# A change to a kernel

A Trainium2 kernel in Tile for eight cores. Each change is traced through the code before it is run; then its result is given, and at the end why.

## The inputs

From the reference program:

~~~python
D_MODEL = 1024
BATCH = 1
SEQ = 1024
DEPTH = 2
GRID_W = 64
N_MIXERS = 2
NA_HEADS = 16
NA_HEAD_DIM = D_MODEL // NA_HEADS
NA_KH = 8
NA_KW = 16
DA_HEADS = 8
DA_HEAD_DIM = D_MODEL // (2 * DA_HEADS)
Q_BLOCK = 128
T5_BUCKETS = 32
T5_MAX_DIST = 128
D_FF = 2816
CONV_WIDTH = 3
PLE_DIM = 256
N_NORMS = 5
N_A_LAYERS = (DEPTH + 1) // 2
N_B_LAYERS = DEPTH // 2
EPS = 1e-6
kernel_name = "hybrid_natten_diffattn_convglu_encoder"
_drawn_inputs = setup_float32
def setup_float32(seed: int = 0) -> dict:
    key = jax.random.key(0)
    ks = jax.random.split(key, 20)
    f32 = jnp.float32
    D, F = D_MODEL, D_FF
    nrm = lambda k, s: jax.random.normal(k, s, f32)
    return {
        'x': nrm(ks[0], (BATCH, SEQ, D)),
        'p': nrm(ks[1], (DEPTH, BATCH, SEQ, PLE_DIM)),
        'norm_g': 1.0 + 0.05 * nrm(ks[2], (DEPTH, N_NORMS, D)),
        'na_w_qkv': nrm(ks[3], (N_A_LAYERS, D, 3 * D)) * D ** -0.5,
        'na_rpb': 0.1 * nrm(ks[4], (N_A_LAYERS, NA_HEADS, 2 * NA_KH - 1, 2 * NA_KW - 1)),
        'na_w_o': nrm(ks[5], (N_A_LAYERS, D, D)) * D ** -0.5,
        'da_w_qkv': nrm(ks[6], (N_B_LAYERS, D, 3 * D)) * D ** -0.5,
        'da_lambda': 0.1 * nrm(ks[7], (N_B_LAYERS, 4, DA_HEAD_DIM)),
        'da_subln_g': 1.0 + 0.05 * nrm(ks[8], (N_B_LAYERS, 2 * DA_HEAD_DIM)),
        'da_w_o': nrm(ks[9], (N_B_LAYERS, D, D)) * D ** -0.5,
        't5_table': 0.1 * nrm(ks[10], (T5_BUCKETS, DA_HEADS)),
        'ffn_w_in': nrm(ks[11], (DEPTH, D, 2 * F)) * D ** -0.5,
        'ffn_conv_w': nrm(ks[12], (DEPTH, CONV_WIDTH, F)) * CONV_WIDTH ** -0.5,
        'ffn_conv_b': 0.02 * nrm(ks[13], (DEPTH, F)),
        'ffn_w_out': nrm(ks[14], (DEPTH, F, D)) * F ** -0.5,
        'ple_w_gate': nrm(ks[15], (DEPTH, D, D)) * D ** -0.5,
        'ple_w_proj': nrm(ks[16], (DEPTH, PLE_DIM, D)) * PLE_DIM ** -0.5,
    }
def setup_float32(seed=0):
    import zlib
    import numpy as np
    out = dict(_drawn_inputs(seed))
    spreads = {}
    factors = {'t5_table': 3.679, 'ffn_conv_b': 3.834}
    for name, (base, spread) in spreads.items():
        noise = np.random.default_rng([zlib.crc32(name.encode()), seed]).standard_normal(out[name].shape)
        drawn = base * np.exp(spread * noise) if base else spread * noise
        out[name] = __import__('jax').numpy.asarray(drawn.astype(out[name].dtype))
    for name, factor in factors.items():
        out[name] = (out[name] * factor).astype(out[name].dtype)
    return out
def setup_inputs():
    return {k: jnp.asarray(v).astype(jnp.bfloat16) for k, v in setup_float32(0).items()}
~~~

## The kernel

This version passes the check below. Parts that the changes do not touch are left out, as marked.

~~~python
from contextlib import ExitStack
import numpy as np
from concourse import bass, mybir
from concourse.libnrt import PhysicalAddress, get_dma_mask_from_physical, logical_to_physical_core_id
BF = mybir.dt.bfloat16
F32 = mybir.dt.float32
A = mybir.AluOpType
AF = mybir.ActivationFunctionType
GROUP = [list(range(8))]
D = 1024
NCH = 11
EPS = 1e-6
# ... lines 13 to 43 left out
def kernel(tc, ins, outs):
# ... lines 45 to 56 left out
    with ExitStack() as es:
# ... lines 58 to 61 left out
        wk = es.enter_context(tc.sbuf_pool(name="work", bufs=2))
        st = es.enter_context(tc.sbuf_pool(name="stat", bufs=3))
        xall = b16.tile([128, 8, 1024], BF, name="xall", tag="b16")
        wqkv0 = cp.tile([128, 8, 3, 128], BF, name="wqkv0")
        wqkv1 = cp.tile([128, 8, 3, 128], BF, name="wqkv1")
        ident = cp.tile([128, 128], BF, name="ident")
        flip = cp.tile([128, 128], BF, name="flip")
        mask = cp.tile([128, 64], BF, name="mask")
        prm = [cp.tile([128, 128], BF, name=f"prm{l}") for l in range(2)]
        neghalf = cp.tile([128, 8], F32, name="neghalf")
        def load_prm(l, eng):
            eng.dma_start(out=prm[l][88:128, :], in_=ins["norm_g"][l].rearrange("n (k p) -> (n k) p", p=128))
            eng.dma_start(out=prm[l][0:33, :], in_=ins["ffn_conv_w"][l].rearrange("t (j p) -> (t j) p", p=128))
            eng.dma_start(out=prm[l][33:44, :], in_=ins["ffn_conv_b"][l].rearrange("(j p) -> j p", p=128))
# ... lines 76 to 82 left out
        nc.gpsimd.memset(neghalf[:], -0.5)
        for t in range(4):
            nc.sync.dma_start(out=xall[:, t, :], in_=x_d[0, t * 128:(t + 1) * 128, :])
        nc.scalar.dma_start(out=ident[:], in_=identity_d[:, :])
# ... lines 87 to 94 left out
        tg = [wk.tile([128, 468], BF, name=f"tg{h}", tag="wT") for h in range(2)]
# ... lines 96 to 103 left out
        nc.sync.dma_start(out=flip[:], in_=flip_d[:, :])
        def make_table(h):
            a = tg[h][:, 0:64]
            win = bass.AP(tensor=a.tensor, offset=a.offset, ap=[list(a.ap[0]), [31, 14], [1, 64]])
            nc.gpsimd.tensor_tensor(out=te[:, h], in0=win,
                                    in1=mask[:].unsqueeze(1).to_broadcast([128, 14, 64]), op=A.add)
# ... lines 110 to 115 left out
        def load_gb(l):
            for i, n in enumerate((1, 3)):
# ... lines 118 to 120 left out
        def load_big(src, after=None):
# ... lines 122 to 128 left out
        def load_win(l, cols, after=None):
            t = wp.tile([128, 8, 256], BF, name="wff", tag="wff")
            hold(t, after)
            at = 0
            for c0, n in cols:
                nc.sync.dma_start(out=t[:, :, at:at + n],
                                  in_=ins["ffn_w_in"][l, :, bass.ds(par * 1408 + c0, n)]
                                  .rearrange("(k p) c -> p k c", p=128))
                at += n
            return t
        def load_wout(l, g, after=None):
# ... lines 140 to 146 left out
        def load_tail1(l, wo_src):
            w = {"val": {}, "gate": {}}
            w["wo"] = load_big(wo_src)
# ... lines 150 to 154 left out
        def load_in(l, w, lo, hi, after=None):
            for kind, g in (ORDER + (("x", 5),))[lo:hi]:
# ... lines 157 to 173 left out
        for j in range(3):
            load_qkv(wqkv1, ins["da_w_qkv"], j)
# ... lines 176 to 186 left out
        S32 = 1.0 / 32.0
        def sq_act(src, acc, scale=S32):
            n = src.shape[-1]
            jk = wk.tile([128, 1024], BF, name="jkA", tag="jkA", bufs=1)
            nc.scalar.activation(jk[:, 0:n], src, AF.Square, scale=scale, accum_out=acc)
        def sq_dve(src, acc, scale, init):
            n = src.shape[-1]
            jk = ap_.tile([128, 1024], BF, name="jkD", tag="pp")
            nc.vector.tensor_tensor_reduce(out=jk[:, 0:n], in0=src, in1=src, scale=scale, scalar=init,
                                           op0=A.mult, op1=A.add, accum_out=acc)
        def pow_sum(a, b):
            w = a.shape[-1]
            s = st.tile([128, w], F32, name="psum_", tag=f"psum{w}")
            nc.gpsimd.tensor_tensor(out=s[:], in0=a, in1=b, op=A.add)
            r = st.tile([128, w], F32, name="prs", tag=f"prs{w}")
            nc.gpsimd.tensor_tensor(out=r[:], in0=s[:], in1=neghalf[:, 0:w], op=A.pow)
            return r
        def pow_eps(a, eps):
            w = a.shape[-1]
            s = st.tile([128, w], F32, name="psum_", tag=f"psum{w}")
            nc.gpsimd.tensor_scalar(out=s[:], in0=a, scalar1=eps, scalar2=None, op0=A.add)
            r = st.tile([128, w], F32, name="prs", tag=f"prs{w}")
            nc.gpsimd.tensor_tensor(out=r[:], in0=s[:], in1=neghalf[:, 0:w], op=A.pow)
            return r
        prmT = []
        def make_prm(l, pt):
            nc.tensor.transpose(pt[:, 0:128], prm[l][:], ident[:])
            t = cp.tile([128, 128], F32, name=f"prmT{l}")
            nc.vector.tensor_copy(t[:], pt[:, 0:128])
# ... lines 216 to 218 left out
        def hilo(r, w):
            hi = st.tile([128, w], BF, name="hi", tag=f"hi{w}")
            nc.vector.tensor_copy(hi[:], r)
            lo = st.tile([128, w], BF, name="lo", tag=f"lo{w}")
            nc.vector.tensor_tensor(out=lo[:], in0=r, in1=hi[:], op=A.subtract)
            return hi, lo
        def spread(dst, hi, lo, w):
            for t in range(w):
                for n, x in enumerate((hi, lo)):
                    nc.tensor.matmul(dst[:, t, :], lhsT=x[:, t:t + 1].to_broadcast([128, 128]), rhs=ident[:],
# ... lines 229 to 231 left out
        def evac_q(dst, pq, rb):
            nc.vector.scalar_tensor_tensor(out=dst.rearrange("p (c j) -> p c j", j=128), in0=rev(pq), scalar=0.125,
                                           in1=rev(rb), op0=A.mult, op1=A.mult)
        QT = ap_.tile([128, 1024], BF, name="QT", tag="QT")
        KT = ap_.tile([128, 1024], BF, name="KT", tag="KT")
        V = ap_.tile([128, 8, 128], BF, name="V", tag="V")
        hT = b16.tile([128, 8, 1024], BF, name="hT", tag="b16")
        osend = ap_.tile([128, 8, 128], BF, name="osend0", tag="osend")
        def warm(p, n):
            for _ in range(n):
                tc.keep_in_program_order(nc.tensor.matmul(p[:, 0:512], lhsT=wz[:], rhs=wz[:].unsqueeze(1).to_broadcast([128, 4, 128]), start=True,
                                                          stop=True))
        class Nat:
            def __init__(self, c, tiles):
# ... lines 246 to 254 left out
                self.sm = st.tile([128, 2], F32, name="sm", tag="sm2")
            def scores(self):
                c, nk, k0 = self.c, self.nk, self.k0
                self.S = [self.tiles("S") for _ in range(2)]
# ... lines 259 to 263 left out
            def soft(self, h):
                nk = self.nk
                bias = ti[h][:] if self.joff is None else te[:, h, self.joff:self.joff + 8, :]
                sb = wk.tile([128, 576], F32, name="sb", tag="sb1")
                nm = st.tile([128, 1], F32, name="nm", tag="nm")
                nc.vector.tensor_tensor_reduce(out=sb[:, 0:nk], in0=self.S[h][:, 0:nk],
                                               in1=bias.rearrange("p r c -> p (r c)"), scale=-1.0, scalar=3.0e38,
                                               op0=A.add, op1=A.min, accum_out=nm[:])
                E = wk.tile([128, 576], BF, name="E", tag="E", bufs=2)
                nc.scalar.activation(E[:, 0:nk], sb[:, 0:nk], AF.Exp, bias=nm[:], scale=-1.0,
                                     accum_out=self.sm[:, h:h + 1])
                self.E[h] = E
            def turn(self, h, cpy):
                nk, E = self.nk, self.E[h]
                pt = self.tiles("pt")
                PT = wk.tile([128, 5, 128], BF, name="PT", tag="PT")
                nfull = nk // 128
                for j in range(nfull):
                    nc.tensor.transpose(pt[:, j * 128:(j + 1) * 128], E[:, j * 128:(j + 1) * 128], ident[:])
                if nk % 128:
                    nc.tensor.transpose(pt[0:64, 512:640], E[:, 512:576], ident[:])
                cpy(PT[:, 0:nfull, :], pt[:, 0:nfull * 128])
                if nk % 128:
                    cpy(PT[0:64, 4, :], pt[0:64, 512:640])
                self.PT[h] = PT
            def values(self):
# ... lines 290 to 301 left out
                rr = st.tile([128, 2], F32, name="rr", tag="rr")
                nc.vector.reciprocal(out=rr[:], in_=self.sm[:])
                o = wk.tile([128, 128], BF, name="o", tag="o")
                nc.vector.tensor_tensor(out=o[:].rearrange("p (h d) -> p h d", h=2),
                                        in0=po[:, 0:128].rearrange("p (h d) -> p h d", h=2),
                                        in1=rr[:].unsqueeze(2).to_broadcast([128, 2, 64]), op=A.mult)
                nc.tensor.matmul(po[:, 128:256], lhsT=o[:], rhs=flip[:], start=True, stop=True)
                nc.scalar.copy(osend[:, self.c, :], po[:, 128:256])
        with tc.psum_pool(name="psA", bufs=2, reuse_waits="tile") as ps:
            def trt(name="tr"):
                return ps.tile([128, 512], BF, name=name, tag="tr", bufs=2)
            def ft(name="f"):
                return ps.tile([128, 512], F32, name=name, tag="f", bufs=6)
            def tilesA(kind):
                return trt() if kind == "pt" else ft()
# ... lines 317 to 319 left out
            def squares(half):
                ss = st.tile([128, 4], F32, name="ss", tag="ss4")
                return ss
            def evac(k, half, pt):
                dst = hT[:, k, half * 512:(half + 1) * 512]
                if k % 2 == 0:
                    nc.scalar.activation(dst, pt[:], AF.Copy, scale=gcols(0, 0, k))
                else:
                    nc.vector.tensor_scalar(out=dst, in0=pt[:], scalar1=gcols(0, 0, k), scalar2=None, op0=A.mult)
            def turn_x(half, ks):
                for k in ks:
                    pt = trt()
                    for t4 in range(4):
                        nc.tensor.transpose(pt[:, t4 * 128:(t4 + 1) * 128],
                                            xall[:, half * 4 + t4, k * 128:(k + 1) * 128], ident[:])
                    evac(k, half, pt)
            def proj(half, j):
                sl = slice(half * 512, (half + 1) * 512)
                p = ft()
                for k in range(8):
                    nc.tensor.matmul(p[:], lhsT=wqkv0[:, k, j, :], rhs=hT[:, k, sl], start=(k == 0), stop=(k == 7))
                return p
            def projv(half):
                pv = ft()
                for t4 in range(4):
                    t = half * 4 + t4
# ... lines 346 to 349 left out
            def rnorm(half, ss):
                r = pow_eps(ss[:], EPS)
                hi, lo = hilo(r[:], 4)
                return r, hi, lo
            def spread_r(half, hi, lo):
                rb_p = ft()
                spread(rb_p[:].rearrange("p (t q) -> p t q", t=4), hi, lo, 4)
                rb = wk.tile([128, 512], F32, name="rb", tag="t2")
                nc.scalar.copy(rb[:], rb_p[:])
                return rb
            def evac_v(half, pv, r):
                for t4 in range(4):
                    nc.scalar.activation(V[:, half * 4 + t4, :], pv[:, t4 * 128:(t4 + 1) * 128], AF.Copy,
                                         scale=r[:, t4:t4 + 1])
            ss = st.tile([128, 4], F32, name="ss", tag="ss4")
            sq_act(xall[:, 0, :], ss[:, 0:1])
            sq_dve(xall[:, 1, :], ss[:, 1:2], 1.0 / D, 0.0)
            sq_act(xall[:, 2, :], ss[:, 2:3])
            turn_x(0, range(8))
            sq_dve(xall[:, 3, :], ss[:, 3:4], 1.0 / D, 0.0)
            pk = proj(0, 1)
            r, hi, lo = rnorm(0, ss)
            make_table(0)
            make_table(1)
            pq = proj(0, 0)
            rb = spread_r(0, hi, lo)
            nc.vector.tensor_tensor(out=KT[:, 0:512], in0=pk[:], in1=rb[:], op=A.mult)
            evac_q(QT[:, 0:512], pq[:], rb[:])
            pv = projv(0)
            evac_v(0, pv, r)
            ss = st.tile([128, 4], F32, name="ss", tag="ss4")
            turn_x(1, range(8))
            sq_act(xall[:, 4, :], ss[:, 0:1])
            sq_dve(xall[:, 5, :], ss[:, 1:2], 1.0 / D, 0.0)
# ... lines 384 to 387 left out
            pk = proj(1, 1)
            sq_act(xall[:, 6, :], ss[:, 2:3])
            sq_dve(xall[:, 7, :], ss[:, 3:4], 1.0 / D, 0.0)
            r, hi, lo = rnorm(1, ss)
# ... lines 392 to 396 left out
            n0.turn(1, nc.scalar.copy)
            pq = proj(1, 0)
# ... lines 399 to 401 left out
            rb = spread_r(1, hi, lo)
            nc.vector.tensor_tensor(out=KT[:, 512:1024], in0=pk[:], in1=rb[:], op=A.mult)
            evac_q(QT[:, 512:1024], pq[:], rb[:])
            n1.turn(0, nc.vector.tensor_copy)
            n1.turn(1, nc.scalar.copy)
# ... lines 407 to 409 left out
        with tc.psum_pool(name="psB", bufs=2, reuse_waits="tile") as ps:
            def tilesB(kind):
                if kind == "S":
                    return ps.tile([128, 576], F32, name="S", tag="S")
                if kind == "pt":
                    return ps.tile([128, 640], BF, name="pt", tag="pt")
# ... lines 416 to 420 left out
            for c in range(3, 9):
# ... lines 422 to 427 left out
                cur.turn(1, nc.scalar.copy)
# ... lines 429 to 432 left out
        def a2a(cc, sem, osend, orecv):
            inc = cc.remote_dma_broadcast_einops(orecv[:], osend[:], remote_sem=sem, rearrange="R p S f -> S p R f")
            cc.wait_inc(sem, inc, acquire=[orecv[:]])
        def swap(cc, sem, dst, src):
            for arm in tc.SwitchCoreId([mybir.EngineType.Pool], n=128):
                phys = arm.pa.phys
                pa = PhysicalAddress.from_phys(phys ^ 1)
                cc.remote_dma(dst, src, remote_sem=sem, pid=pa.pnc, routing_id=pa.rid,
                              dma_engine_mask=get_dma_mask_from_physical(phys, phys ^ 1))
            cc.wait_inc(sem, 16, acquire=[dst])
        def gather(cc, sem, dst, src):
            inc = cc.remote_dma_broadcast_einops(dst, src, remote_sem=sem, repeat="R p f -> S p R f")
            cc.wait_inc(sem, inc, acquire=[dst])
        def to_rank0(cc, sem, dst, src):
            for arm in tc.SwitchCoreId([mybir.EngineType.Pool], n=256):
# ... lines 448 to 451 left out
                cc.remote_dma(dst(rank), src, remote_sem=sem, pid=pa.pnc, routing_id=pa.rid,
                              dma_engine_mask=get_dma_mask_from_physical(phys, to))
                if rank == 0:
# ... lines 455 to 457 left out
                    cc.wait_inc(sem, n, acquire=[dst(r) for r in range(8)])
        def recv_bufs(l):
            b = {}
            b["o"] = ap_.tile([128, 8, 128], BF, name=f"orecv{l}", tag="orecv")
            b["h2"] = ap_.tile([128, 8, 130], BF, name=f"h2P{l}", tag="h2P")
            b["y"] = [ap_.tile([128, 512], BF, name=f"yr{l}{n}", tag=f"yr{n}") for n in range(2)]
            b["every"] = ap_.tile([128, 10, 16], BF, name=f"every{l}")
            nc.gpsimd.memset(b["every"][:], 0.0)
            return b, [b["o"][:], b["h2"][:], b["y"][0][:], b["y"][1][:], b["every"][:]]
        TT = cp.tile([128, 1920], BF, name="TT", tag="te")
        lamn = cp.tile([128, 1], F32, name="lamn")
        subg = cp.tile([128, 1], F32, name="subg")
        def layer1_prep(pt, y):
            make_prm(1, pt)
            brow = cp.tile([128, 4, 4], BF, name="brow")
            for n in range(4):
                nc.tensor.matmul(y[:, n * 4:n * 4 + 4], lhsT=oh[:, n::4], rhs=t5[:], start=True, stop=True)
            nc.vector.tensor_copy(brow[:].rearrange("p q n -> p n q"),
# ... lines 476 to 494 stand in the diff
            def b(self, name="b"):
                return self.ps.tile([128, 512], F32, name=name, tag="b", bufs=3)
            def tr(self, name="tr"):
                return self.ps.tile([128, 1024], BF, name=name, tag="tr", bufs=2)
            def ppart(self):
                W = self.W
                pT = wk.tile([128, 2, 128], BF, name="pT", tag="pT", bufs=1)
                pt = self.tr()
                for k in range(2):
                    nc.tensor.transpose(pt[:, k * 128:(k + 1) * 128], W["p"][:, k * 128:(k + 1) * 128], ident[:])
                nc.scalar.copy(pT[:], pt[:, 0:256])
                pp = ap_.tile([128, 1024], BF, name="pp", tag="pp")
                self.pp = pp
                for n in range(2):
                    y = self.b()
                    for k in range(2):
# ... lines 511 to 530 stand in the diff
                g = gb[l][0]
                a2a(self.cc, self.sems[0], self.osend, B["o"])
                hO = ap_.tile([128, 8, 130], BF, name=f"h2O{l}", tag="h2O")
                nc.gpsimd.memset(hO[:, :, 0:1], 0.0)
# ... lines 535 to 562 stand in the diff
                    self.evac4(pts[n], l, 2, n, lambda k, m: hO[:, k:k + m, 1:129])
            def evac4(self, pt, l, norm, n, dst):
                k = n * 4
                for i in range(2):
                    nc.scalar.activation(dst(k + i, 1), pt[:, i * 128:(i + 1) * 128].unsqueeze(1), AF.Copy,
                                         scale=gcols(l, norm, k + i))
                nc.vector.tensor_tensor(out=dst(k + 2, 2), in0=pt[:, 256:512].rearrange("p (k t) -> p k t", k=2),
                                        in1=gcols(l, norm, k + 2, 2).unsqueeze(2).to_broadcast([128, 2, 128]),
                                        op=A.mult)
            def share(self):
                l, hO, hP, every = self.l, self.hO, self.B["h2"], self.B["every"]
                edges = ap_.tile([128, 16], BF, name=f"edges{l}")
                ev = edges[:].rearrange("p (k e) -> p k e", e=2)
                swap(self.cc, self.sems[1], hP[:], hO[:])
# ... lines 577 to 587 left out
            def ffn(self):
                l, W, hO, hP, B = self.l, self.W, self.hO, self.B["h2"], self.B
                x1 = self.x1
                vals = {}
                def do_val(g, sides):
# ... lines 593 to 595 left out
                    for i in range(2 if g < 5 else 1):
                        for s in sides:
                            for k in range(8):
                                nc.tensor.matmul(v[:, i, s, :], lhsT=W["val"][2 * g + i][:, k, :],
                                                 rhs=(hO, hP)[s][:, k, 1:129], start=(k == 0), stop=(k == 7))
                gv = ap_.tile([128, NCH, 2, 128], BF, name="gv", tag="gv")
# ... lines 602 to 605 left out
                load_tail2(l, W, hP[0:1, 0, 1:2])
# ... lines 607 to 609 left out
                for g in range(6):
# ... lines 611 to 613 left out
                    t2 = wk.tile([128, 2, 2, 128], F32, name="t2", tag="t2")
                    for i in range(n):
                        j = 2 * g + i
                        pg = self.b("pg")[:, 0:260].rearrange("p (s t) -> p s t", s=2)
                        for s in range(2):
                            for k in range(8):
                                nc.tensor.matmul(pg[:, s, :], lhsT=W["gate"][j][:, k, :], rhs=(hO, hP)[s][:, k, :],
                                                 start=(k == 0), stop=(k == 7))
                        t0 = wk.tile([128, 2, 128], F32, name="t0", tag="t0")
                        nc.scalar.activation(t0[:], pg[:, :, 1:129], AF.Identity, scale=P[:, 11 + j:12 + j],
                                             bias=P[:, 33 + j:34 + j])
                        t1 = wk.tile([128, 2, 128], F32, name="t1", tag="t1")
                        nc.vector.scalar_tensor_tensor(out=t1[:], in0=pg[:, :, 0:128], scalar=P[:, j:j + 1],
                                                       in1=t0[:], op0=A.mult, op1=A.add)
                        nc.vector.scalar_tensor_tensor(out=t2[:, i], in0=pg[:, :, 2:130],
                                                       scalar=P[:, 22 + j:23 + j], in1=t1[:], op0=A.mult, op1=A.add)
                    ge = wk.tile([128, 2, 2, 128], BF, name="ge", tag="ge")
                    nc.scalar.activation(ge[:, 0:n], t2[:, 0:n], AF.Gelu_apprx_tanh)
                    v = vals[g][:].rearrange("p (i s t) -> p i s t", i=2, s=2)
# ... lines 633 to 678 stand in the diff
                y = self.b("yg")
                for k in range(8):
                    nc.tensor.matmul(y[:, 0:256], lhsT=h4T[:, k, :], rhs=self.W["plegate"][k // 2][:, k % 2, s],
                                     start=(k == 0), stop=(k == 7))
                th = wk.tile([128, 256], BF, name="th", tag="t0")
                nc.scalar.activation(th[:], y[:, 0:256], AF.Tanh, scale=r4[:])
                u = wk.tile([128, 256], BF, name="u", tag="t1")
                nc.vector.tensor_tensor(out=u[:], in0=th[:], in1=self.pp[:, s], op=A.mult)
                nc.vector.tensor_tensor(out=dst, in0=u[:], in1=x2p[:, s], op=A.add)
                return u
        osend1 = ap_.tile([128, 8, 128], BF, name="osend1", tag="osend")
        QT1 = ap_.tile([128, 1024], BF, name="QT1", tag="QT")
        KT1 = ap_.tile([128, 1024], BF, name="KT1", tag="KT")
        V1 = ap_.tile([128, 8, 128], BF, name="V1", tag="V")
# ... lines 693 to 695 left out
        with tc.psum_pool(name="psT0", bufs=1, reuse_waits="tile") as ps:
            with tc.collective(replica_groups=GROUP, shared_outs=sh0, sems=5) as cc:
                T = Tail(0, W0, osend, xres, cc, cc.sems, B0, ps)
                T.project()
                layer1_prep(T.tr(), T.b())
                h4T, r4, x2p = T.ffn()
            B1, sh1 = recv_bufs(1)
            xg = b16.tile([128, 4, 8, 256], BF, name="xg", tag="b16")
# ... lines 704 to 707 left out
            cc = es_cc.enter_context(tc.collective(replica_groups=GROUP,
                                                   shared_outs=sh1 + [xg[:], rg3[:], fin[:]], sems=14))
            xb3 = wk.tile([128, 1024], BF, name="xb3", tag="h", bufs=4)
            x3 = ap_.tile([128, 1024], F32, name="x30", tag="xA")
            ss4 = st.tile([128, 4], F32, name="ssq", tag="ss4")
            us = []
            for q in range(4):
                s = slice(q * 256, (q + 1) * 256)
                us.append(T.ple(q, h4T, r4, x2p, xb3[:, s]))
                pt = T.tr()
                for i in range(2):
                    k = 2 * q + i
                    nc.tensor.transpose(pt[:, i * 128:(i + 1) * 128], xb3[:, k * 128:(k + 1) * 128], ident[:])
                for i in range(2):
                    k = 2 * q + i
                    nc.scalar.activation(h1T[:, k, :], pt[:, i * 128:(i + 1) * 128], AF.Copy, scale=gcols(1, 0, k))
# ... lines 724 to 730 stand in the diff
            load_in(1, W1, 3, 11, rg[0:1, 0:1])
            load_gb(1)
# ... lines 733 to 758 stand in the diff
                        nc.tensor.matmul(pv[t // 4][:, (t % 4) * 128:(t % 4) * 128 + 128],
                                         lhsT=xg[:, q, t, kk * 128:(kk + 1) * 128], rhs=wqkv1[:, k, 2, :],
                                         start=(k == 0 and t % 4 == 0), stop=(k == 7 and t % 4 == 3))
            for t in range(8):
                nc.scalar.activation(V1[:, t, :], pv[t // 4][:, (t % 4) * 128:(t % 4) * 128 + 128], AF.Copy,
                                     scale=rg[:, t:t + 1])
        with tc.psum_pool(name="psI", bufs=1, reuse_waits="tile") as ps:
            class Dif:
                def __init__(self, i):
                    self.i = i
                    self.E, self.dg, self.sm = [None, None], [None, None], [None, None]
                def scores(self):
                    i = self.i
                    self.S = [ps.tile([128, 1024], F32, name="S", tag="S", bufs=2) for _ in range(2)]
                    for n in range(2):
                        for m in range(2):
                            nc.tensor.matmul(self.S[m][:, n * 512:(n + 1) * 512],
                                             lhsT=QT1[m * 64:(m + 1) * 64, i * 128:(i + 1) * 128],
                                             rhs=KT1[m * 64:(m + 1) * 64, n * 512:(n + 1) * 512], start=True,
                                             stop=True)
                def mx(self, m):
                    i = self.i
                    self.sb = wk.tile([128, 1024], F32, name="sb1", tag="sb1")
                    self.nm = st.tile([128, 1], F32, name="nm", tag="nm")
                    nc.vector.tensor_tensor_reduce(out=self.sb[:], in0=self.S[m][:],
                                                   in1=TT[:, 896 - 128 * i:1920 - 128 * i], scale=-1.0, scalar=3.0e38,
                                                   op0=A.add, op1=A.min, accum_out=self.nm[:])
                def exp(self, m):
                    e = wk.tile([128, 1024], BF, name="e", tag="h", bufs=4)
                    sm = st.tile([128, 1], F32, name="sm", tag="sm")
                    nc.scalar.activation(e[:], self.sb[:], AF.Exp, bias=self.nm[:], scale=-1.0, accum_out=sm[:])
                    self.E[m], self.sm[m] = e, sm
                def diag(self, m):
# ... lines 792 to 801 stand in the diff
                    pw = ps.tile([128, 8, 128], F32, name="pw", tag="pw")
                    for j in range(8):
                        for m in range(2):
# ... lines 805 to 811 stand in the diff
                        nc.tensor.matmul(self.po[:], lhsT=self.wT[:, j, :], rhs=V1[:, j, :], start=(j == 0),
                                         stop=(j == 7))
                    ss = st.tile([128, 1], F32, name="sso", tag="sso")
                    sq_act(self.po[:], ss[:], float(128 ** -0.5))
                    self.r = pow_eps(ss[:], EPS)
                def send(self):
                    o = wk.tile([128, 128], BF, name="o", tag="o")
                    nc.vector.tensor_scalar(out=o[:], in0=self.po[:], scalar1=self.r[:], scalar2=None, op0=A.mult)
                    pot = ps.tile([128, 128], BF, name="pot", tag="pot")
                    nc.tensor.transpose(pot[:], o[:], ident[:])
                    nc.vector.tensor_scalar(out=osend1[:, self.i, :], in0=pot[:], scalar1=subg[:], scalar2=None,
                                            op0=A.mult)
            prev = None
# ... lines 825 to 841 left out
        with tc.psum_pool(name="psT1", bufs=1, reuse_waits="tile") as ps:
            T = Tail(1, W1, osend1, x3, cc, cc.sems[5:10], B1, ps)
            T.project()
            h4T, r4, x2p = T.ffn()
            xf = ap_.tile([128, 1024], BF, name="xf", tag="xres")
            for q in range(4):
                s = slice(q * 256, (q + 1) * 256)
                T.ple(q, h4T, r4, x2p, xf[:, s])
# ... lines 850 to 853 left out
~~~

## The check

Each version is built for the chip and then run in the instruction-level simulator with its race detector on. The run must end, and the outputs must be finite and agree with the reference within bounds. A version can fail by a data race, a semaphore race, a deadlock, NaN or inf, wrong values, a read of memory that it has not written, or a refusal by the build. The simulator fills memory that was never written with NaN and refuses most reads of bytes that still belong to an earlier tile. Tile gives a tile its slot at its first write; tiles of one tag take their slots in the order in which the code first writes them, while other ready work may be reordered; a deadlock over slots is found when the kernel is built.

## Change 1, to the kernel above

~~~diff
--- before.py
+++ after.py
@@ -476,19 +476,20 @@
                                   y[:, 0:16].rearrange("p (n q) -> p n q", n=4))
             nc.sync.dma_start(out=t5_s[0, 0:2048].rearrange("(q p n) -> p q n", q=4, n=4), in_=brow[:])
             nc.sync.dma_start(out=TT[:], in_=bass.AP(tensor=t5_s, offset=0, ap=[[1, 128], [1, 1920]]))
-            sl_ = st.tile([128, 2], F32, name="sl", tag="sl")
+            sl_ = st.tile([128, 2], F32, name="sl", tag="sl", bufs=1)
             lj = wk.tile([128, 64], F32, name="lj", tag="lj", bufs=1)
             for i in range(2):
                 nc.vector.tensor_tensor_reduce(out=lj[:], in0=lam[:, 2 * i, :], in1=lam[:, 2 * i + 1, :], scale=1.0,
                                                scalar=0.0, op0=A.mult, op1=A.add, accum_out=sl_[:, i:i + 1])
-            el = st.tile([128, 2], F32, name="el", tag="el")
+            el = st.tile([128, 2], F32, name="el", tag="s4", bufs=1)
             nc.scalar.activation(el[:], sl_[:], AF.Exp)
             nc.vector.tensor_tensor(out=lamn[:], in0=el[:, 1:2], in1=el[:, 0:1], op=A.subtract)
             nc.vector.tensor_scalar(out=lamn[:], in0=lamn[:], scalar1=-LAMBDA_INIT, scalar2=None, op0=A.add)
             nc.vector.tensor_scalar(out=subg[:], in0=sg[:], scalar1=1.0 - LAMBDA_INIT, scalar2=None, op0=A.mult)
+        PARTS = (slice(0, 512), slice(512, 768), slice(768, 1024))
         class Tail:
             def __init__(self, l, W, osend, res, cc, sems, B, ps):
-                self.l, self.W, self.osend, self.res = l, W, osend, res
+                self.l, self.W, self.osend, self.res0 = l, W, osend, res
                 self.cc, self.sems, self.B, self.ps = cc, sems, B, ps
             def a(self, name="a"):
                 return self.ps.tile([128, 512], F32, name=name, tag="a", bufs=3)
@@ -511,20 +512,42 @@
                         nc.tensor.matmul(y[:], lhsT=pT[:, k, :], rhs=W["proj"][:, k, n * 512:(n + 1) * 512],
                                          start=(k == 0), stop=(k == 1))
                     nc.scalar.activation(pp[:, n * 512:(n + 1) * 512], y[:], AF.Copy, scale=0.5)
-            def norm_first(self, y, g):
-                self.tmp = wk.tile([128, 1024], F32, name="tmp", tag="sb1")
-                self.ss = st.tile([128, 2], F32, name="ssn", tag="ssn")
-                sq_act(y[:], self.ss[:, 0:1])
-                self.sse = st.tile([128, 1], F32, name="sse", tag="sse")
-                nc.gpsimd.tensor_scalar(out=self.sse[:], in0=self.ss[:, 0:1], scalar1=EPS, scalar2=None, op0=A.add)
-                nc.vector.tensor_tensor(out=self.tmp[:, 0:512], in0=y[:], in1=g[:, 0:512], op=A.mult)
-            def norm_second(self, y, g):
-                sq_act(y[:], self.ss[:, 1:2])
-                nc.vector.tensor_tensor(out=self.tmp[:, 512:1024], in0=y[:], in1=g[:, 512:1024], op=A.mult)
-                return pow_sum(self.sse[:], self.ss[:, 1:2])
-            def add(self, outt, r, res, n):
-                s = slice(n * 512, (n + 1) * 512)
-                nc.vector.scalar_tensor_tensor(out=outt[:, s], in0=self.tmp[:, s], scalar=r[:], in1=res[:, s],
+            def begin(self, res, ssr):
+                self.tmp = wk.tile([128, 1024], BF, name="tmp", tag="sb1")
+                self.sy, self.s1, self.s2 = [st.tile([128, 3], F32, name=f"sn{i}", tag=f"sn{i}", bufs=1) for i in range(3)]
+                self.res, self.ssr = res, ssr
+            def part(self, i, y, g):
+                s = PARTS[i]
+                n = s.stop - s.start
+                sq_act(y[:, 0:n], self.sy[:, i:i + 1])
+                nc.vector.tensor_tensor(out=self.tmp[:, s], in0=y[:, 0:n], in1=g[:, s], op=A.mult)
+                jk = wk.tile([128, 512], BF, name="jkP", tag="sb1")
+                nc.vector.tensor_tensor_reduce(out=jk[:, 0:n], in0=self.res[:, s], in1=self.tmp[:, s], scale=2.0 / D,
+                                               scalar=0.0, op0=A.mult, op1=A.add, accum_out=self.s1[:, i:i + 1])
+                sq_act(self.tmp[:, s], self.s2[:, i:i + 1])
+                if i == 1:
+                    hs = st.tile([128, 4], F32, name="hs", tag="hs", bufs=1)
+                    self.h1, self.h2, self.hy, self.he = [hs[:, i:i + 1] for i in range(4)]
+                    add = nc.gpsimd.tensor_tensor
+                    add(out=self.hy, in0=self.sy[:, 0:1], in1=self.sy[:, 1:2], op=A.add)
+                    nc.gpsimd.tensor_scalar(out=self.he, in0=self.hy, scalar1=EPS, scalar2=None, op0=A.add)
+                    add(out=self.h1, in0=self.s1[:, 0:1], in1=self.s1[:, 1:2], op=A.add)
+                    add(out=self.h2, in0=self.s2[:, 0:1], in1=self.s2[:, 1:2], op=A.add)
+            def factor(self):
+                self.r = pow_sum(self.he, self.sy[:, 2:3])
+                return self.r
+            def total(self):
+                r = self.r
+                tt = st.tile([128, 4], F32, name="tt", tag="tt", bufs=2)
+                a, b, c, d = [tt[:, i:i + 1] for i in range(4)]
+                add = nc.vector.tensor_tensor
+                add(out=a, in0=self.h2, in1=self.s2[:, 2:3], op=A.add)
+                add(out=b, in0=self.h1, in1=self.s1[:, 2:3], op=A.add)
+                nc.vector.scalar_tensor_tensor(out=c, in0=a, scalar=r[:], in1=b, op0=A.mult, op1=A.add)
+                nc.vector.scalar_tensor_tensor(out=d, in0=c, scalar=r[:], in1=self.ssr, op0=A.mult, op1=A.add)
+                return d
+            def add(self, outt, res, s):
+                nc.vector.scalar_tensor_tensor(out=outt[:, s], in0=self.tmp[:, s], scalar=self.r[:], in1=res[:, s],
                                                op0=A.mult, op1=A.add)
             def project(self):
                 l, W, B = self.l, self.W, self.B
@@ -535,28 +558,34 @@
                 nc.gpsimd.memset(hO[:, :, 129:130], 0.0)
                 x1 = ap_.tile([128, 1024], F32, name=f"x1{l}", tag=("xA", "xB")[l])
                 self.x1, self.hO = x1, hO
-                py = [self.a() for _ in range(2)]
-                for n in range(2):
+                res = self.res0
+                ssr = st.tile([128, 1], F32, name="ssr", tag="ssr", bufs=1)
+                sqr = st.tile([128, 1], F32, name="sqr", tag="sqr", bufs=1)
+                sq_act(res[:], sqr[:])
+                nc.gpsimd.tensor_scalar(out=ssr[:], in0=sqr[:], scalar1=EPS, scalar2=None, op0=A.add)
+                self.begin(res, ssr[:])
+                self.ppart()
+                for i, s in enumerate(PARTS):
+                    y = self.a()
                     for k in range(8):
-                        nc.tensor.matmul(py[n][:], lhsT=B["o"][:, k, :],
-                                         rhs=W["wo"][k // 2][:, k % 2, n * 512:(n + 1) * 512],
-                                         start=(k == 0), stop=(k == 7))
-                    if n == 0:
-                        self.norm_first(py[0], g)
-                r = self.norm_second(py[1], g)
-                ss = st.tile([128, 2], F32, name="ssx", tag="ssx")
-                sse = st.tile([128, 1], F32, name="sse", tag="sse")
-                for n in range(2):
-                    self.add(x1, r, self.res, n)
-                    sq_act(x1[:, n * 512:(n + 1) * 512], ss[:, n:n + 1])
-                nc.gpsimd.tensor_scalar(out=sse[:], in0=ss[:, 0:1], scalar1=EPS, scalar2=None, op0=A.add)
-                r2 = pow_sum(sse[:], ss[:, 1:2])
-                self.ppart()
+                        nc.tensor.matmul(y[:, 0:s.stop - s.start], lhsT=B["o"][:, k, :],
+                                         rhs=W["wo"][k // 2][:, k % 2, s], start=(k == 0), stop=(k == 7))
+                    self.part(i, y, g)
+                self.factor()
+                ss1 = self.total()
+                r2 = st.tile([128, 1], F32, name="r2", tag="r2", bufs=1)
+                nc.gpsimd.tensor_tensor(out=r2[:], in0=ss1, in1=neghalf[:, 0:1], op=A.pow)
+                self.ss1 = ss1
+                for s in PARTS:
+                    self.add(x1, res, s)
                 h = wk.tile([128, 1024], BF, name="hn", tag="h", bufs=4)
                 pts = [self.tr(), self.tr()]
                 for n in range(2):
                     s = slice(n * 512, (n + 1) * 512)
-                    nc.vector.tensor_scalar(out=h[:, s], in0=x1[:, s], scalar1=r2[:], scalar2=None, op0=A.mult)
+                    if n == 0:
+                        nc.scalar.activation(h[:, s], x1[:, s], AF.Copy, scale=r2[:])
+                    else:
+                        nc.vector.tensor_scalar(out=h[:, s], in0=x1[:, s], scalar1=r2[:], scalar2=None, op0=A.mult)
                     for k4 in range(4):
                         k = n * 4 + k4
                         nc.tensor.transpose(pts[n][:, k4 * 128:(k4 + 1) * 128], h[:, k * 128:(k + 1) * 128], ident[:])
@@ -633,46 +662,52 @@
                     nc.vector.tensor_tensor(out=gv[:, 2 * g:2 * g + n], in0=v[:, 0:n], in1=ge[:, 0:n], op=A.mult)
                     if g + 3 < 6:
                         do_val(g + 3, (0, 1))
-                def wout(py, s, n, stop):
+                def wout(py, side, s, stop):
                     for j in range(NCH):
-                        nc.tensor.matmul(py[:], lhsT=gv[:, j, s, :],
-                                         rhs=W["out"][j // 2][:, j % 2, n * 512:(n + 1) * 512],
+                        nc.tensor.matmul(py[:, 0:s.stop - s.start], lhsT=gv[:, j, side, :],
+                                         rhs=W["out"][j // 2][:, j % 2, s],
                                          start=(j == 0), stop=(stop and j == NCH - 1))
                 xh = ap_.tile([128, 1024], F32, name=f"xh{l}", tag="xC")
                 nc.vector.tensor_tensor(out=xh[:], in0=x1[:], in1=self.pp[:], op=A.add)
                 ys = [ap_.tile([128, 512], BF, name=f"ys{l}{n}", tag=f"ys{n}") for n in range(2)]
                 for n in range(2):
                     yP = self.b("yP")
-                    wout(yP, 1, n, True)
+                    wout(yP, 1, slice(n * 512, (n + 1) * 512), True)
                     nc.scalar.copy(ys[n][:], yP[:])
                     swap(self.cc, self.sems[3 + n], B["y"][n][:], ys[n][:])
                 g = gb[l][1]
-                py = [self.a() for _ in range(2)]
-                for n in range(2):
-                    wout(py[n], 0, n, False)
-                    nc.tensor.matmul(py[n][:], lhsT=ident[:], rhs=B["y"][n][:], start=False, stop=True)
-                    if n == 0:
-                        self.norm_first(py[0], g)
-                r = self.norm_second(py[1], g)
-                xb = wk.tile([128, 1024], BF, name="xb", tag="h", bufs=4)
+                x1b = wk.tile([128, 1024], BF, name="x1b", tag="h", bufs=4)
+                nc.vector.tensor_copy(x1b[:], x1[:])
                 h4T = ap_.tile([128, 8, 128], BF, name=f"h4T{l}", tag="hkT")
                 x2p = ap_.tile([128, 1024], F32, name=f"x2{l}", tag=("xB", "xA")[l])
-                pts = [self.tr(), self.tr()]
-                ss = st.tile([128, 2], F32, name="ssx", tag="ssx")
-                sse = st.tile([128, 1], F32, name="sse", tag="sse")
+                self.begin(x1, self.ss1)
+                for i, s in enumerate(PARTS):
+                    y = self.a()
+                    n, at = s.start // 512, s.start % 512
+                    m = s.stop - s.start
+                    wout(y, 0, s, False)
+                    nc.tensor.matmul(y[:, 0:m], lhsT=ident[:], rhs=B["y"][n][:, at:at + m], start=False, stop=True)
+                    self.part(i, y, g)
+                r = self.factor()
+                dr = wk.tile([128, 128], BF, name="dr", tag="o")
+                nc.vector.tensor_scalar(out=dr[:], in0=ident[:], scalar1=r[:], scalar2=None, op0=A.mult)
                 for n in range(2):
-                    self.add(xb, r, x1, n)
-                for n in range(2):
+                    pt = self.b("xT")
                     for k4 in range(4):
                         k = n * 4 + k4
-                        nc.tensor.transpose(pts[n][:, k4 * 128:(k4 + 1) * 128], xb[:, k * 128:(k + 1) * 128], ident[:])
-                    self.evac4(pts[n], l, 4, n, lambda k, m: h4T[:, k:k + m, :])
-                for n in range(2):
-                    sq_act(xb[:, n * 512:(n + 1) * 512], ss[:, n:n + 1], 2.0 * S32)
-                nc.gpsimd.tensor_scalar(out=sse[:], in0=ss[:, 0:1], scalar1=4.0 * EPS, scalar2=None, op0=A.add)
-                r4 = pow_sum(sse[:], ss[:, 1:2])
-                for n in range(2):
-                    self.add(x2p, r, xh, n)
+                        ks = slice(k * 128, (k + 1) * 128)
+                        nc.tensor.matmul(pt[:, k4 * 128:(k4 + 1) * 128], lhsT=x1b[:, ks], rhs=ident[:], start=True,
+                                         stop=False)
+                        nc.tensor.matmul(pt[:, k4 * 128:(k4 + 1) * 128], lhsT=self.tmp[:, ks], rhs=dr[:],
+                                         start=False, stop=True)
+                    self.evac4(pt, l, 4, n, lambda k, m: h4T[:, k:k + m, :])
+                ss2 = self.total()
+                s4 = st.tile([128, 1], F32, name="s4", tag="s4", bufs=1)
+                nc.gpsimd.tensor_scalar(out=s4[:], in0=ss2, scalar1=4.0, scalar2=None, op0=A.mult)
+                r4 = st.tile([128, 1], F32, name="r4", tag="r4", bufs=1)
+                nc.gpsimd.tensor_tensor(out=r4[:], in0=s4[:], in1=neghalf[:, 0:1], op=A.pow)
+                for s in PARTS:
+                    self.add(x2p, xh, s)
                 return h4T, r4, x2p
             def ple(self, q, h4T, r4, x2p, dst):
                 s = slice(q * 256, (q + 1) * 256)
@@ -724,7 +759,7 @@
                 gather(cc, cc.sems[q], xg[:, q], h1T[:, 2 * q:2 * q + 2, :].rearrange("p k t -> p (k t)"))
                 sq_act(xb3[:, s], ss4[:, q:q + 1])
                 nc.vector.tensor_tensor(out=x3[:, s], in0=us[q][:], in1=x2p[:, s], op=A.add)
-            st1 = st.tile([128, 1], F32, name="st1", tag="st1")
+            st1 = st.tile([128, 1], F32, name="st1", tag="st1", bufs=1)
             nc.vector.tensor_reduce(out=st1[:], in_=ss4[:], axis=mybir.AxisListType.X, op=A.add)
             rown = pow_eps(st1[:], EPS)
             gather(cc, cc.sems[4], rg3[:], rown[:])
@@ -733,26 +768,38 @@
             pq = [T.a("pq") for _ in range(2)]
             pk = [T.b("pk") for _ in range(2)]
             pv = [T.a("pv0"), T.b("pv1")]
+            rb1 = wk.tile([128, 1024], F32, name="rb1", tag="sb1")
+            def qk(q, kk, j, dst, half):
+                k = 2 * q + kk
+                nc.tensor.matmul(dst[half][:], lhsT=wqkv1[:, k, j, :],
+                                 rhs=xg[:, q, 4 * half:4 * half + 4, kk * 128:(kk + 1) * 128],
+                                 start=(k == 0), stop=(k == 7))
             for q in range(4):
-                for kk in range(2):
-                    k = 2 * q + kk
-                    for j, dst in ((1, pk), (0, pq)):
-                        for half in range(2):
-                            nc.tensor.matmul(dst[half][:], lhsT=wqkv1[:, k, j, :],
-                                             rhs=xg[:, q, 4 * half:4 * half + 4, kk * 128:(kk + 1) * 128],
-                                             start=(k == 0), stop=(k == 7))
-                if q == 3:
+                if q == 2:
                     hi, lo = hilo(rg, 8)
-                    rb1 = wk.tile([128, 1024], F32, name="rb1", tag="sb1")
+                    je = st.tile([128, 1], F32, name="je", tag="sqr", bufs=1)
+                    nc.scalar.activation(je[:], lo[:, 0:1], AF.Exp)
                     for half in range(2):
                         rbp = T.ps.tile([128, 512], F32, name="rbp", tag="tr", bufs=2)
                         spread(rbp[:].rearrange("p (t q) -> p t q", t=4), hi[:, 4 * half:4 * half + 4],
                                lo[:, 4 * half:4 * half + 4], 4)
                         nc.scalar.copy(rb1[:, half * 512:(half + 1) * 512], rbp[:])
-                    for half in range(2):
+                if q < 3:
+                    for kk in range(2):
+                        for j, dst in ((1, pk), (0, pq)):
+                            for half in range(2):
+                                qk(q, kk, j, dst, half)
+                else:
+                    for j, dst in ((1, pk), (0, pq)):
+                        for half in range(2):
+                            for kk in range(2):
+                                qk(q, kk, j, dst, half)
+                    for j, half in ((1, 0), (1, 1), (0, 0), (0, 1)):
                         s = slice(half * 512, (half + 1) * 512)
-                        nc.vector.tensor_tensor(out=KT1[:, s], in0=pk[half][:], in1=rb1[:, s], op=A.mult)
-                        evac_q(QT1[:, s], pq[half][:], rb1[:, s])
+                        if j == 1:
+                            nc.vector.tensor_tensor(out=KT1[:, s], in0=pk[half][:], in1=rb1[:, s], op=A.mult)
+                        else:
+                            evac_q(QT1[:, s], pq[half][:], rb1[:, s])
                 for t in range(8):
                     for kk in range(2):
                         k = 2 * q + kk
@@ -792,10 +839,11 @@
                     r = st.tile([128, 1], F32, name="r", tag="r")
                     nc.vector.reciprocal(out=r[:], in_=self.sm[m][:])
                     d = wk.tile([128, 128], BF, name="d", tag="d", bufs=4)
+                    eng = nc.vector if self.i == 7 and m == 1 else nc.gpsimd
                     if m == 0:
-                        nc.gpsimd.tensor_scalar(out=d[:], in0=flip[:], scalar1=r[:], scalar2=None, op0=A.mult)
+                        eng.tensor_scalar(out=d[:], in0=flip[:], scalar1=r[:], scalar2=None, op0=A.mult)
                     else:
-                        nc.gpsimd.tensor_scalar(out=d[:], in0=flip[:], scalar1=r[:], scalar2=lamn[:], op0=A.mult,
+                        eng.tensor_scalar(out=d[:], in0=flip[:], scalar1=r[:], scalar2=lamn[:], op0=A.mult,
                                                 op1=A.mult)
                     self.dg[m] = d
                 def combine(self):
@@ -805,7 +853,11 @@
                             nc.tensor.matmul(pw[:, j, :], lhsT=self.E[m][:, j * 128:(j + 1) * 128],
                                              rhs=self.dg[m][:], start=(m == 0), stop=(m == 1))
                     self.wT = wk.tile([128, 8, 128], BF, name="wT", tag="wT")
-                    nc.scalar.copy(self.wT[:], pw[:])
+                    if self.i < 6:
+                        nc.scalar.copy(self.wT[:], pw[:])
+                    else:
+                        nc.vector.tensor_copy(self.wT[:, 0:4], pw[:, 0:4])
+                        nc.scalar.copy(self.wT[:, 4:8], pw[:, 4:8])
                 def values(self):
                     self.po = ps.tile([128, 128], F32, name="po", tag="po")
                     for j in range(8):
~~~

### Trace

1. Hunks in order.
 - `sl_` goes to one slot. `el` moves to tag `s4` with one slot. `PARTS` (512, 256, 256 columns) is new, and `self.res` becomes `self.res0`.
 - `norm_first`/`norm_second`/`add` become `begin`/`part`/`factor`/`total`/`add`: bf16 `tmp` and `jkP` on tag `sb1`, stats on `sn0..2`, `hs`, `tt`.
 - `project`: three `a` banks, `ppart` moved forward, new `ssr`, `sqr`, `r2`.
 - `ffn`: `wout` takes a slice; `x1b` on `h`, `dr` on `o`; two `b` banks `xT` replace bf16 transposes; new `s4`, `r4`.
 - `st1` goes to one slot.
 - Layer-1 QKV: `rb1` and the `rg` spread move to `q == 2`, with `je` on `sqr`; the last trip is reordered.
 - `Dif`: the last `d` goes to VectorE; the `wT` copy is split for i ≥ 6.

2. Algebra of `total`. `sq_act` scales by 1/32, so `s2` holds the mean of tmp² by parts. `s1` holds 2·sum(res·tmp)/1024.
 - c = (h2+s2[2])·r + (h1+s1[2]), and d = c·r + ssr. That is mean((res+r·tmp)²) plus the EPS inside `ssr`.
 - Project's `d` becomes `ss1`, already with EPS, and is `ffn`'s `ssr`. So `ss2` = mean(x2²)+EPS, and `s4` = 4·ss2.
 - The old form used scale 2·S32 with 4·EPS, which is the same number. The factor r also agrees: `he` = sy0+sy1+EPS, plus sy2 in `pow_sum`.

3. Columns read before written? `hs` is formed at i == 1 from columns 0 and 1 of `sy`, `s1` and `s2`, all written by then. `factor` and `total` read column 2 after i == 2. The comprehension `for i in range(4)` has its own scope, so `part`'s i survives. No unwritten byte is read.

4. Do `tmp` and three `jkP` fit tag `sb1` with `bufs=2`?
 - `tmp` takes slot 0 at its first multiply. `jkP` of part 0 takes slot 1 and ends with its own reduce, as nobody reads it.
 - `jkP` of part 1 then needs a slot while `tmp` is live. Under strict rotation it would need slot 0, and the reduce that writes it reads `tmp`: a cycle. Slots, however, are handed out from a free pool on release, so part 1 takes slot 1, and part 2 likewise.
 - In `ffn` the new `tmp` takes the freed slot 1. Its `jkP` then needs project's `tmp` released, which happens at the three `self.add(x1, res, s)`. Those depend on nothing in `ffn`.
 - `rb1` is first written after all of these, in a free slot. The Dif tiles follow. No cycle.

5. One-slot stats. `sn0..2` and `hs` are rewritten in `ffn` only after project's `factor` and `total` have read them, and those precede everything `ffn` needs.
 - `tt` has two slots: `ss1` stays live while `ffn`'s `total` fills the second. Layer 1 finds both free.
 - `el` is read into `lamn` in `layer1_prep`, before `s4` is written in `ffn`.
 - `sqr`: layer 0, then `je`, then layer 1, each done before the next. `r4` of layer 0 ends with `ple`. All close.

6. Space in `stat`: removed are ssn, sse, ssx (9 slots), 2 of sl, 3 of el, 2 of st1, together 16. Added are sn 3, hs 1, tt 2, ssr, sqr, r2, s4, r4: 11. No tag of `work` grows, since bf16 `tmp` is smaller than the F32 tiles on `sb1`. The total shrinks.

7. PSUM in the tails: 3 `a`, 3 `b`, 2 `tr` make 8 banks, as before. Three project parts take three `a`. `rbp` [128,512] F32 is 2 KiB, a `tr` bank. `b` in `ffn` runs yP, yP, xT, xT, yg; each is released by its evacuation, and neither yP waits on an xT.

8. Accumulation in `xT`. For each k4: `x1b` by `ident` with `start=True, stop=False`, then `tmp` by `dr` with `start=False`. Four pairs share one bank. The Trainium skill's PSUM page says a first matmul clears the written bits of the whole bank, so may `x1b` of k4 = 1, ready before `dr`, be issued between the pair of k4 = 0? Then `dr`'s product would overwrite.
 - Two TensorE instructions on the same bank of one tile keep queue order. The unchanged `pw` loop, `start=(m == 0)` over j with `dg[0]` ready before `dg[1]`, has the same shape: four j per bank.
 - The Trainium skill has matmuls completing in program order. Thus pair 0 finishes before pair 1's clear, and finished columns keep their data.

9. Values of `xT`: x1bᵀ·I + tmpᵀ·diag(r) = x2ᵀ, in F32 and with bf16 operands. `dr` rounds r to bf16, at most about 0.4 per cent on one branch; `x2p` uses the F32 `r`. Comparable to the former bf16 `xb`. `evac4` slices 128 and 256 columns of an F32 tile; bf16 outputs go to SBUF, which is legal. ScalarE and VectorE read one bank here, and Tile serialises two engines on a bank, as it does for `y` in `part`.

10. Lifetimes of large tiles. `x1b` replaces `xb` on `h` (4 slots): hn, x1b, xb3 precede the e tiles. `x2p` of layer 1 takes `xA` after `x3`, last read in project's `add`. Layer 0's `x1` (`xA`) is last read by parts, `xh` and `x1b`, ahead of `x3`. `dr` on `o` ends before Dif's `o`.

11. `ppart` forward: it reads `W["p"]`, `W["proj"]`, `ident`. Its `tr` tile is written before `pts`, its two `b` tiles before later ones. The slots of those weights are in left-out lines; no printed line makes them wait on `wo`.

12. QKV. At q == 2, `hilo(rg, 8)` reads what `gather(cc, cc.sems[4], rg3[:], rown[:])` delivers, its wait having `acquire=[dst]`. The line defining `rg` is left out. That gather needs only `rown`, so the earlier read makes PE wait without a cycle. `je` is an Exp of a written `lo`, finite and unread. For q = 3 each dst still sees k = 6 then k = 7 with stop at 7; for q = 0 k = 0 starts. `rb1` halves are full before the evacuations.

13. Dif. `nc.vector.tensor_scalar` takes F32 pointer scalars `r` and `lamn` of the same dtype, which is legal. `pw[:, 0:4]` is 2 KiB, bank 0, and `pw[:, 4:8]` bank 1, so VectorE and ScalarE are on different banks. `wT` is covered whole.

14. GpSimd additions touch only SBUF columns; `y` in PSUM is read by ScalarE and VectorE alone, one PSUM input each. Reduce accumulators are F32.

15. Nothing fails on the printed lines. The riskiest access is the paired accumulation in `xT`, closed by TensorE order within a bank; next is `jkP` beside `tmp`, closed by free-pool slots. The forecast is a pass.

Verdict before the run: it passes the check (chance of passing: 84 in 100).

### Result

The version passed the check.

## Why change 1 passed

A near version deadlocked:

~~~text
concourse.bass_interp.DeadlockException: Deadlock detected!
Tile tt_2090 (needed by I-2091, InstTensorTensor from kernel.py::544) is waiting for a slot of tag 'tt' (without tag= or offset=, a tile's tag is its name) of pool 'stat' (bufs=1); all of that tag's slots are held by tt_1014.
Tile yg_2188 (needed by I-2189, InstMatmult from kernel.py::716) is waiting for a slot of tag 'b' of pool 'psT0' (bufs=3); all of that tag's slots are held by yg_2116, yg_2140, yg_2164.
If the tiles on a line above must be live at the same time, raise bufs= for their tag or give some of them another tag.
[cut]
~~~

From that version to this one:

~~~diff
--- before.py
+++ after.py
@@ -482,5 +482,5 @@
                 nc.vector.tensor_tensor_reduce(out=lj[:], in0=lam[:, 2 * i, :], in1=lam[:, 2 * i + 1, :], scale=1.0,
                                                scalar=0.0, op0=A.mult, op1=A.add, accum_out=sl_[:, i:i + 1])
-            el = st.tile([128, 2], F32, name="el", tag="el", bufs=1)
+            el = st.tile([128, 2], F32, name="el", tag="s4", bufs=1)
             nc.scalar.activation(el[:], sl_[:], AF.Exp)
             nc.vector.tensor_tensor(out=lamn[:], in0=el[:, 1:2], in1=el[:, 0:1], op=A.subtract)
@@ -539,5 +539,5 @@
             def total(self):
                 r = self.r
-                tt = st.tile([128, 4], F32, name="tt", tag="tt", bufs=1)
+                tt = st.tile([128, 4], F32, name="tt", tag="tt", bufs=2)
                 a, b, c, d = [tt[:, i:i + 1] for i in range(4)]
                 add = nc.vector.tensor_tensor
@@ -778,5 +778,5 @@
                 if q == 2:
                     hi, lo = hilo(rg, 8)
-                    je = st.tile([128, 1], F32, name="je", tag="je", bufs=1)
+                    je = st.tile([128, 1], F32, name="je", tag="sqr", bufs=1)
                     nc.scalar.activation(je[:], lo[:, 0:1], AF.Exp)
                     for half in range(2):
~~~

The place that could most easily have broken is the lifetime of `tt`. `project` keeps a column of it: `ss1 = self.total()`, `self.ss1 = ss1`. Then `self.begin(x1, self.ss1)` hands that column to `ffn` as `self.ssr`, and the second `total` reads it in the instruction writing `d`: `scalar=r[:], in1=self.ssr`. That read comes after the second `tt` has been first written by `add(out=a, ...)`. So old and new `tt` must be live together, and `tag="tt", bufs=2` is the line that allows it.

The near version had `bufs=1`. Its message names the pair: `tt_2090` waits for a slot of `tt` "held by tt_1014". The holder is released only after the read into `d`, and `d` lies in the tile that cannot get the slot: a cycle. The `yg` line in the message is likely a consequence: `yg` is evacuated with `scale=r4[:]`, `r4` comes from `ss2`, so three `yg` tiles fill tag `b`.

The other two differing lines, `el` on `s4` and `je` on `sqr`, share slots instead of taking new ones; the part of the message shown does not mention them. The rule, that a tile keeps its slot until its last reader, comes from the message and the code.

On a chip. No chip run of this version is shown, and a pass in the simulator leaves that open.

The trace in hindsight. Step 5 decided it: "`tt` has two slots: `ss1` stays live while `ffn`'s `total` fills the second."

False: step 7, "`b` in `ffn` runs yP, yP, xT, xT, yg"; the gate loop also takes `self.b("pg")`, 11 times per tail, before the yP tiles, and `yg` is taken in `ple`, not in `ffn`. Step 10, "hn, x1b, xb3 precede the e tiles": `xb3` is layer 0's only, and layer 1's hn and x1b follow the e tiles. Its "`dr` on `o` ends before Dif's `o`" likewise holds for layer 0 alone: layer 1's `dr` follows Dif's `o` tiles.

Step 4 states its free-pool claim without a source; Tile's scheduler does hand out slots from a free pool, and the pass agrees with it. Step 8's worry about the `xT` pairs is settled for the simulator. Steps 11 and 12 rested partly on left-out lines (weight slots, `rg`). Step 6's counts hold: 16 slots removed, 11 added.

To carry over. When a helper returns a slice of its own tile and a later call of the same helper reads that slice while filling a new tile of the same tag, check that the tag has a slot for both.
